# A change to a kernel

A Trainium2 kernel in raw Bass. Each change is traced through the code before it is run; then its result is given, and at the end why.

## The inputs

From the reference program:

~~~python
D_MODEL = 1024
BATCH = 1
SEQ = 1024
DEPTH = 2
DEC_BATCH = 8
DEC_SEQ = 16
PAST_LEN = 128
CHUNK = 64
N_A_LAYERS = DEPTH // 2
N_B_LAYERS = DEPTH - N_A_LAYERS
RET_HEADS = 4
RET_DK = D_MODEL // RET_HEADS
RET_DV = 2 * RET_DK
RET_QK_W = RET_HEADS * RET_DK
RET_VW = RET_HEADS * RET_DV
RET_IN = 2 * RET_QK_W + 2 * RET_VW
ROPE_BASE = 10000.0
FOX_HEADS = 8
FOX_KV_HEADS = 4
FOX_GROUP = FOX_HEADS // FOX_KV_HEADS
FOX_DH = 128
FOX_W = FOX_HEADS * FOX_DH
FOX_IN = 2 * FOX_W
KV_W = FOX_KV_HEADS * FOX_DH
KV_OUT = 2 * KV_W + FOX_HEADS
Q_BLOCK = 128
EPS = 1e-6
kernel_name = 'yoco_retention_fox_streaming_step'
F32 = jnp.float32
_drawn_inputs = setup_inputs
def setup_inputs(seed: int = 0) -> dict:
    key = jax.random.key(seed)
    ks = jax.random.split(key, 32)
    D = D_MODEL
    nrm = jax.random.normal
    s_d = D ** -0.5
    return {
        'x_prompt': nrm(ks[0], (BATCH, SEQ, D), F32),
        'x_sample': nrm(ks[1], (DEC_BATCH, DEC_SEQ, D), F32),
        'state_ret': 0.05 * nrm(ks[2], (N_A_LAYERS, DEC_BATCH, RET_HEADS, RET_DK, RET_DV), F32),
        'cache_k': nrm(ks[3], (DEC_BATCH, PAST_LEN, FOX_KV_HEADS, FOX_DH), F32),
        'cache_v': nrm(ks[4], (DEC_BATCH, PAST_LEN, FOX_KV_HEADS, FOX_DH), F32),
        'cache_logf': jax.nn.log_sigmoid(2.0 + nrm(ks[5], (DEC_BATCH, PAST_LEN, FOX_HEADS), F32)),
        'c_prompt': nrm(ks[6], (BATCH, D), F32),
        'c_sample': nrm(ks[7], (DEC_BATCH, D), F32),
        'a_norm_g': 1.0 + 0.02 * nrm(ks[8], (N_A_LAYERS, D), F32),
        'a_ada_w': 0.5 * s_d * nrm(ks[9], (N_A_LAYERS, D, 3 * D), F32),
        'a_ada_b': 0.02 * nrm(ks[10], (N_A_LAYERS, 3 * D), F32),
        'a_w_in': s_d * nrm(ks[11], (N_A_LAYERS, D, RET_IN), F32),
        'a_gn_g': 1.0 + 0.02 * nrm(ks[12], (N_A_LAYERS, RET_VW), F32),
        'a_w_out': (RET_VW ** -0.5) * nrm(ks[13], (N_A_LAYERS, RET_VW, D), F32),
        'kv_norm_g': 1.0 + 0.02 * nrm(ks[14], (D,), F32),
        'kv_ada_w': 0.5 * s_d * nrm(ks[15], (D, 2 * D), F32),
        'kv_ada_b': 0.02 * nrm(ks[16], (2 * D,), F32),
        'kv_w': s_d * nrm(ks[17], (D, KV_OUT), F32),
        'kv_fb': 2.0 + 0.1 * nrm(ks[18], (FOX_HEADS,), F32),
        'k_norm_g': 1.0 + 0.02 * nrm(ks[19], (FOX_DH,), F32),
        'b_norm_g': 1.0 + 0.02 * nrm(ks[20], (N_B_LAYERS, D), F32),
        'b_ada_w': 0.5 * s_d * nrm(ks[21], (N_B_LAYERS, D, 3 * D), F32),
        'b_ada_b': 0.02 * nrm(ks[22], (N_B_LAYERS, 3 * D), F32),
        'b_w_in': s_d * nrm(ks[23], (N_B_LAYERS, D, FOX_IN), F32),
        'b_q_norm_g': 1.0 + 0.02 * nrm(ks[24], (N_B_LAYERS, FOX_DH), F32),
        'b_w_out': (FOX_W ** -0.5) * nrm(ks[25], (N_B_LAYERS, FOX_W, D), F32),
    }
def setup_inputs(seed=0):
    import zlib
    import numpy as np
    out = dict(_drawn_inputs(seed))
    spreads = {}
    factors = {'cache_logf': 6.835,
     'a_gn_g': 8.0,
     'kv_norm_g': 2.98,
     'k_norm_g': 2.89,
     'b_norm_g': 8.0,
     'b_ada_b': 7.695,
     'b_q_norm_g': 8.0}
    for name, (base, spread) in spreads.items():
        noise = np.random.default_rng([zlib.crc32(name.encode()), seed]).standard_normal(out[name].shape)
        drawn = base * np.exp(spread * noise) if base else spread * noise
        out[name] = __import__('jax').numpy.asarray(drawn.astype(out[name].dtype))
    for name, factor in factors.items():
        out[name] = (out[name] * factor).astype(out[name].dtype)
    return out
~~~

## The kernel

This version passes the check below. Parts that the changes do not touch are left out, as marked.

~~~python
from contextlib import ExitStack, contextmanager
import numpy as np
import concourse.bass as bass
from concourse import mybir
F32 = mybir.dt.float32
F32R = mybir.dt.float32r
ALU = mybir.AluOpType
ACT = mybir.ActivationFunctionType
AX = mybir.AxisListType
P = 128
D = 1024
SEQ = 1024
DEC_BATCH, DEC_SEQ, PAST = 8, 16, 128
TOKENS = SEQ + DEC_BATCH * DEC_SEQ
TILES = TOKENS // P
PT = SEQ // P
RH, DK, DV = 4, 256, 512
VW = RH * DV
FH, KVH, DH = 8, 4, 128
KT = D // P
CW = 512
SUBS = 4
KS = KT // SUBS
NB3 = 384
# ... lines 25 to 27 left out
BR = 32
ROOM = 14976
AT_NF, AT_CK, AT_CKT, AT_NFS, AT_Q = 0, 1024, 5120, 6144, 8192
AT_LATE, AT_V, AT_K, AT_MASK = 9216, 11776, 14336, 14848
def tables():
    f = np.float32
    pos = np.concatenate([np.arange(SEQ), PAST + np.tile(np.arange(DEC_SEQ), DEC_BATCH)]).astype(f)
    half = DK // 2
# ... lines 36 to 64 left out
class Program:
    def __init__(self, nc, ctx, dram, table):
        self.nc, self.ctx, self.dram, self.table = nc, ctx, dram, table
        self.raw = self.sb("w_raw", [P, 2, KS, CW])
        with ExitStack() as below:
            below.enter_context(nc.sbuf_tensor("below_w", [P, KT * CW], F32))
            ada_0 = below.enter_context(nc.sbuf_tensor("ada_w0", [P, KT, CW], F32))
            below.enter_context(nc.sbuf_tensor("between_w", [P, KT * CW], F32))
# ... lines 73 to 78 left out
        self.hi_done = self.sem("w_hi_done")
        self.ident = self.sb("ident", [P, P])
# ... lines 81 to 83 left out
        self.cT = self.sb("cT", [P, KT, BR])
        self.mod_a = [self.sb(f"mod_a{m}", [P, KT, DEC_BATCH + 1]) for m in range(3)]
        self.mod_b = [self.sb(f"mod_b{m}", [P, KT, DEC_BATCH + 1]) for m in range(3)]
    def sb(self, name, shape, dt=F32):
        return self.ctx.enter_context(self.nc.sbuf_tensor(name, shape, dt))
    def sem(self, name):
        return self.ctx.enter_context(self.nc.semaphore(name))
# ... lines 91 to 130 left out
def split_hi(pr, act, chunk, slot, sub, gain=None):
    act.wait_ge(pr.raw_landed[sub % 2], chunk * (SUBS // 2) * 32 + (sub // 2 + 1) * 32)
    if gain is None:
        act.copy(pr.w_hi[:, slot, sub * KS:(sub + 1) * KS, :], pr.raw[:, sub % 2]).then_inc(pr.hi_done, 1)
        return
    for i in range(KS):
        k = sub * KS + i
        ins = act.activation(pr.w_hi[:, slot, k, :], pr.raw[:, sub % 2, i], ACT.Copy, scale=gain[:, k:k + 1])
    ins.then_inc(pr.hi_done, 1)
def split_lo(pr, dve, chunk, slot, sub, gain=None):
    dve.wait_ge(pr.hi_done, chunk * SUBS + sub + 1)
    if gain is None:
        dve.tensor_tensor(pr.w_lo[:, slot, sub * KS:(sub + 1) * KS, :], pr.raw[:, sub % 2],
                          pr.w_hi[:, slot, sub * KS:(sub + 1) * KS, :].bitcast(F32), ALU.subtract).then_inc(pr.raw_split, 1)
# ... lines 145 to 147 left out
        ins = dve.scalar_tensor_tensor(pr.w_lo[:, slot, k, :], pr.raw[:, sub % 2, i], gain[:, k:k + 1],
                                       pr.w_hi[:, slot, k, :].bitcast(F32), ALU.mult, ALU.subtract)
# ... lines 150 to 158 left out
def intake(pr, room, x_rows, weights, after):
    nc, dr = pr.nc, pr.dram
    ROT, RT = 4, 12
    CHUNKS = 8
    AHEAD = 4
    BLOCK = 2 * P
    hT_hi, hT_lo = pr.hT_hi, pr.hT_lo
    def tiles_of(c):
# ... lines 167 to 180 stand in the diff
        return t // 2 if t % 2 and t < 2 * SUBS else None
    with ExitStack() as ctx:
        sb = lambda n, s, dt=F32: ctx.enter_context(nc.sbuf_tensor(f"in_{n}", s, dt))
        ps = lambda n, s: ctx.enter_context(nc.psum_tensor(f"in_{n}", s, F32))
        sem = lambda n: pr.sem("in_" + n)
        x = room[:, 0:TILES * D]
        xv = x.rearrange("p (t d) -> p t d", t=TILES)
        xs, ht = (room[:, o:o + 2 * TOKENS].rearrange("p (a c) -> p a c", a=2) for o in (TILES * D, TILES * D + 2 * TOKENS))
        off = [0]
        def part_of_x(n):
            off[0] += n
            assert off[0] <= TILES * D
            return x[:, off[0] - n:off[0]]
# ... lines 194 to 210 stand in the diff
        ada_rows = view(room, TILES * D + 4 * TOKENS, CW)
        fold = view(room, TILES * D + 4 * TOKENS + CW, BR)
        stat = sb("stat", [P, 3, TILES])
# ... lines 214 to 227 stand in the diff
        stored = [sem(f"stored{s}") for s in range(4)]
        side_landed = [sem(f"side_landed{e}") for e in range(2)]
        side_tab, side_c_ready, side_used, rows_read = sem("side_tab"), sem("side_c_ready"), sem("side_used"), sem("rows_read")
        side_turned, side_mod, gate_stored = sem("side_turned"), sem("side_mod"), sem("gate_stored")
        VALUES = TILES * (CHUNKS - ROT)
        def low_done(m):
            return rotated, RT * ROT + m + 1
# ... lines 235 to 242 left out
        def _(sp):
            def side_load(q):
                for e in range(2):
# ... lines 246 to 250 left out
                    for h, (w, c0) in enumerate(halves):
                        sp.dma_start(side_w[e][:, 2 * h:2 * h + 2], w[k * P:(k + 1) * P, c0:c0 + 2 * CW].rearrange("p (j c) -> p j c", j=2)).then_inc(side_landed[e], 16)
            def ada_block(m):
                if m >= 2:
                    sp.wait_ge(*summed[m - 2])
                for e in range(2):
                    rows = slice(4 * e * P, 4 * (e + 1) * P)
                    for h in range(2):
# ... lines 259 to 264 stand in the diff
            sp.dma_start(c_rows[0:DEC_BATCH], dr["c_sample"]).then_inc(c_in, 16)
# ... lines 266 to 284 stand in the diff
                sp.dma_start(side_bias[rows, 0, :], dr[f"{m}_ada_b"][0:1, 4 * CW:6 * CW].rearrange("o (j c) -> (o j) c", c=CW)).then_inc(side_tab, 16)
            for r, m in ((1, "kv"), (2, "b")):
                sp.dma_start(side_bias[:, r, :], dr[f"{m}_ada_b"][0:1, 0:4 * CW].rearrange("o (j c) -> (o j) c", c=CW)).then_inc(side_tab, 16)
            for c in range(CHUNKS):
                for t in range(tiles_of(c)):
# ... lines 290 to 299 left out
        def _(pool):
            pool.wait_ge(*cleared)
            for h in range(2):
                src = dr["a_ada_b"][0:1, h * D:(h + 1) * D].rearrange("o (m c) -> o m c", m=4)
# ... lines 304 to 310 stand in the diff
                for m, g in ((1, "kv_norm_g"), (2, "b_norm_g")):
                    pool.dma_start(pr.norm_g[:, m, :], dr[g].rearrange("a (k p) -> p (a k)", p=P)).then_inc(bias_in, 16)
                pool.dma_start(pr.gn_g[:, :, :], dr["a_gn_g"].rearrange("a (n k p) -> p (a n) k", p=P, k=KT)).then_inc(bias_in, 16)
            for sub in range(2, SUBS):
                split_lo(pr, pool, 0, 0, sub)
            for c in range(CHUNKS):
# ... lines 317 to 323 stand in the diff
                        place = slice(t * P, (t + 1) * P), slice((c - ROT) * CW, (c - ROT + 1) * CW)
                        pool.wait_ge(evac, tile_no(c, t) + 1)
                        pool.dma_start(dr["v_hi"][place], ost[:, s, :]).then_inc(stored[s], 16)
                        pool.wait_ge(*low_done(TILES * (c - ROT) + t))
                        pool.dma_start(dr["v_lo"][place], ost[:, s + 1, :]).then_inc(stored[s + 1], 16)
                    if (c, t) == gates_at:
                        pool.wait_ge(rows_read, 1)
                        for j in range(4):
                            dst = dr["gate"][j // 2, :, (j % 2) * CW:(j % 2 + 1) * CW].rearrange("b (a c) -> b a c", a=4)
                            pool.dma_start(dst, side_rows[0][BR * j:BR * j + DEC_BATCH + 1]).then_inc(gate_stored, 16)
            pr.qk_stored = [(stored[s], 16 * (RT // 4)) for s in range(4)]
            pr.v_stored = [[(stored[s], 16 * (RT + (TILES * (h + 1) + 1 - s // 2) // 2)) for s in range(4)] for h in range(RH)]
            pr.intake_stored = pr.v_stored[-1]
            pr.intake_gates = [(gate_stored, 64)]
            pr.intake_free = [(side_used, 2 * len(slots)), (side_turned, 2), (side_mod, 2), (evac, tile_no(CHUNKS - 1, TILES - 1) + 1), low_done(VALUES - 1)]
        @block.scalar
        def _(act):
# ... lines 341 to 367 stand in the diff
                    s, use = slot_of(c, t)
                    at = (c, t + 2)
                    if at in slot_at:
                        q = slot_at[at]
# ... lines 372 to 383 stand in the diff
                            act.wait_ge(*low_done(m - 2))
                        dst = ost[:, s, :] if t == PT else ost[:, s, :].bitcast(F32R)
                        act.copy(dst, ps_o[:, bank(c, t), :]).then_inc(evac, 1)
                    i = split_at(c, t)
                    if i is not None:
                        split_hi(pr, act, c + 1, (c + 1) % 2, i)
        @block.tensor
        def _(pe):
            def ada(m):
                pe.wait_ge(ada_in[m % 2], 64 * (m // 2 + 1))
                if m:
                    pe.wait_ge(*mods_out[m - 1])
                for e in range(2):
                    for j in range(4):
                        ins = pe.matmul(ps_side[BR * j:BR * (j + 1), :], pr.cT[:, 4 * e + j, :], pr.ada[m % 2][:, 4 * e + j, :],
                                        start=e == 0, stop=e == 1, tile_position=(0, BR * j), skip_group_check=True)
                ins.then_inc(ada_done, 1)
            def fold_rows(m):
                pe.wait_ge(*rows_out[m])
# ... lines 403 to 420 stand in the diff
                                        start=k + m == 0, stop=k == KT - 1 and m == 2)
                else:
                    for m, (h, w) in enumerate(((hT_hi, pr.w_hi), (hT_hi, pr.w_lo), (hT_lo, pr.w_hi))):
                        ins = pe.matmul(ps_o[:, bank(c, t), :], h[:, k, t * P:(t + 1) * P], w[:, s, k, :],
                                        start=k + m == 0, stop=k == KT - 1 and m == 2)
                if k == KT - 1:
                    ins.then_inc(out_done, 1)
            def side_steps(q):
                r = q // 4
# ... lines 430 to 436 stand in the diff
                        pe.matmul(ps_side[BR * j:BR * (j + 1), :], sel_bias[:, j, :], side_bias[:, r, :],
                                  start=True, stop=True, tile_position=(0, BR * j), skip_group_check=True)
                pe.wait_ge(side_c_ready, q + 1)
                for e in range(2):
                    pe.wait_ge(side_landed[e], 32 * q + 32)
                    for j in range(4):
                        ins = pe.matmul(ps_side[BR * j:BR * (j + 1), :], side_c[:, q % 2, e, :], side_w[e][:, j, :],
                                        start=False, stop=True, tile_position=(0, BR * j), skip_group_check=True)
                    ins.then_inc(side_used, 1)
            def side_end(r):
                pe.wait_ge(rows_read, r + 1)
                if r == 2:
                    pe.wait_ge(side_mod, 1)
# ... lines 450 to 484 stand in the diff
                            pe.wait_ge(*low_done(n - RT * ROT - 3))
                    for k in range(KT):
                        products(c, t, k)
                    if (c, t) in slot_at:
                        side_steps(slot_at[c, t])
                    if (c, t) in end_at:
                        side_end(end_at[c, t])
        @block.vector
        def _(dve):
            def scaled_rows(g):
                part = slice(3 * g, 3 * g + 3)
                dve.wait_ge(*squared[g])
                dve.tensor_scalar(stat[:, 1, part], stat[:, 0, part], 1.0 / D, EPS, ALU.mult, ALU.add).then_inc(prepared, 1)
                dve.wait_ge(*root_of[g])
                dve.reciprocal(pr.rstd[:, part], stat[:, 2, part]).then_inc(prepared, 1)
                dve.wait_ge(*inverted[g])
                for t in range(3 * g, 3 * g + 3):
                    dve.tensor_scalar(xv[:, t], xv[:, t], pr.rstd[:, t:t + 1], None, ALU.mult).then_inc(prepared, 1)
            def rows(m):
# ... lines 504 to 506 left out
                dve.tensor_tensor(ada_rows, ps_side, ada_bias[:, m, :], ALU.add).then_inc(prepared, 1)
            def mods(m):
                dve.wait_ge(*folded[m])
                new = ps_side[:, 0:4 * BR].rearrange("p (a b) -> p a b", a=4)[:, :, 0:DEC_BATCH + 1]
                dve.tensor_copy(pr.mod_b[0][:, 2 * m:2 * m + 2, :], new[:, 0:2])
# ... lines 512 to 551 stand in the diff
            chain = Chain(dve, own)
            for c in range(CHUNKS):
                for t in range(tiles_of(c)):
                    i = split_at(c, t)
# ... lines 556 to 562 stand in the diff
                        x1, x2 = stage[:, s1, 0:NB3], stage[:, s2, 0:NB3]
                        co, si = cs[:, 0, n * NB3:(n + 1) * NB3], cs[:, 1, n * NB3:(n + 1) * NB3]
                        a, b = tmp[:, 0, 0:NB3], tmp[:, 1, 0:NB3]
# ... lines 566 to 568 left out
                        if m > 1:
                            dve.wait_ge(rotated, m - 1)
                        chain.link(dve.tensor_tensor(a, x1, co, ALU.mult))
                        chain.link(dve.tensor_tensor(b, x2, si, ALU.mult))
                        dve.tensor_tensor(ost[:, s1, 0:NB3], a, b, ALU.subtract).then_inc(rotated, 1)
                        dve.wait_ge(rotated, m)
                        chain.link(dve.tensor_tensor(a, x2, co, ALU.mult))
                        chain.link(dve.tensor_tensor(b, x1, si, ALU.mult))
                        dve.tensor_tensor(ost[:, s2, 0:NB3], a, b, ALU.add).then_inc(rotated, 1)
                    if c >= ROT:
                        (s, use), m = slot_of(c, t), TILES * (c - ROT) + t
                        dve.wait_ge(evac, tile_no(c, t) + 1)
                        dve.wait_ge(stored[s + 1], 16 * use)
                        dve.tensor_tensor(ost[:, s + 1, :].bitcast(F32R), ps_o[:, bank(c, t), :], ost[:, s, :], ALU.subtract).then_inc(rotated, 1)
                    if (c, t) in rows_at:
                        r = rows_at[c, t]
                        dve.wait_ge(side_used, 8 * (r + 1))
                        if r:
                            dve.wait_ge(rotated, RT * ROT)
                        dve.tensor_copy(side_rows[r], quarter(ps_side)).then_inc(rows_read, 1)
                    if (c, t) in end_at:
                        r = end_at[c, t]
                        dve.wait_ge(side_turned, r)
                        modulation(pr, dve, r, ps_t[:, 2, :]).then_inc(side_mod, 1)
                    if c and i is not None:
                        split_lo(pr, dve, c + 1, (c + 1) % 2, i)
def trunk(pr, room, x_rows, weights, after):
    nc, dr = pr.nc, pr.dram
# ... lines 597 to 603 left out
    hT_hi, hT_lo = pr.hT_hi, pr.hT_lo
# ... lines 605 to 608 left out
    with ExitStack() as ctx:
        sb = lambda n, s, dt=F32: ctx.enter_context(nc.sbuf_tensor(f"trunk_{n}", s, dt))
# ... lines 611 to 622 left out
        gate = at(9216, 2, D)
# ... lines 624 to 628 left out
        part = lambda o, n: pr.parts[:, o:o + n]
# ... lines 630 to 652 left out
        stat = sb("stat", [P, 3, T])
# ... lines 654 to 657 left out
        ps = ctx.enter_context(nc.psum_tensor("trunk_ps", [P, 8, 512], F32))
        PS_S, PS_O, PS_U, PS_STR, PS_T = 2, 3, 4, 6, 7
        STRIP = [(3, PS_S), (0, PS_U), (1, PS_U + 1), (2, PS_T)]
        ps_t = ps[:, 4:8, :].rearrange("p (a b) c -> p a b c", a=2)
# ... lines 662 to 676 left out
        x_in = [sem(f"x_in{i}") for i in range(4)]
        gate_in = [sem(f"gate_in{i}") for i in range(2)]
        tab_in, wf_in = sem("tab_in"), sem("wf_in")
        turned, hi_done, h_ready, scaled, shifted = sem("turned"), sem("hi_done"), sem("h_ready"), sem("scaled"), sem("shifted")
        xs_ready = sem("xs_ready")
        out_done, evac_dve, evac_act = sem("out_done"), sem("evac_dve"), sem("evac_act")
        added, squared, var, root, recip = sem("added"), sem("squared"), sem("var"), sem("root"), sem("recip")
# ... lines 684 to 705 left out
        pr.tail_in = pr.sem("tail_in")
# ... lines 707 to 925 left out
        def _(pe):
# ... lines 927 to 976 left out
            def strips(h, q):
# ... lines 978 to 991 left out
                for j, bank in STRIP:
                    part = slice(BR * j, BR * (j + 1))
# ... lines 994 to 1003 left out
            def turn(i):
                s = i // T
                if s == 0:
                    pe.wait_ge(o_in[i % 2], 16 * (i // 2 + 1))
                else:
                    pe.wait_ge(xs_ready, i - T + 1)
                if i >= 2:
                    if (i - 2) // T < 1:
                        pe.wait_ge(h_ready, i - 1)
                    else:
                        pe.wait_ge(scaled, i - 2 - T + 1)
                if s == 2 and i % T < 2:
                    pe.wait_ge(f_own, 3)
                if i < 2:
                    pe.wait_ge(strip_new, 16 * RH)
                    pe.wait_ge(half_ready, 2 * T)
                    pe.wait_ge(o_scaled, T * RH)
                for k in range(KT):
                    ins = pe.transpose(ps_t[:, i % 2, k // 4, (k % 4) * P:(k % 4 + 1) * P], rows[:, i % 2, k * P:(k + 1) * P], pr.ident[:, :])
                ins.then_inc(turned, 1)
# ... lines 1024 to 1112 left out
        def _(act):
# ... lines 1114 to 1116 left out
            def high(i):
                tok = slice((i % T) * P, (i % T + 1) * P)
                if i < T:
                    act.wait_ge(turned, i + 1)
                    act.copy(hT_hi[:, :, tok], k_of(i % 2)).then_inc(hi_done, 1)
                else:
                    act.wait_ge(shifted, i - T + 1)
                    act.copy(hT_hi[:, :, tok], z[:, :, :]).then_inc(hi_done, 1)
            def scaled_rows(i):
                t = i % T
                act.wait_ge(turned, i - 1)
                act.activation(rows[:, i % 2], x1[:, t], ACT.Copy, scale=stat[:, 2, t:t + 1]).then_inc(xs_ready, 1)
# ... lines 1129 to 1198 left out
        def _(pool):
            def shift(i):
                t, mod = i % T, i // T
                B = pr.mod_b[mod]
# ... lines 1203 to 1295 left out
        def _(dve):
# ... lines 1297 to 1351 left out
            def half_low(t, half):
                dve.wait_ge(half_hi, 2 * t + half + 1)
                part = slice(4 * half, 4 * half + 4)
                tok = slice(t * P, (t + 1) * P)
                dve.tensor_tensor(hT_lo[:, part, tok], ps[:, PS_T, :].rearrange("p (k c) -> p k c", c=P), hT_hi[:, part, tok].bitcast(F32), ALU.subtract).then_inc(half_ready, 1)
            def low(i):
                tok = slice((i % T) * P, (i % T + 1) * P)
                dve.wait_ge(hi_done, i + 1)
                src = k_of(i % 2) if i < T else z[:, :, :]
                dve.tensor_tensor(hT_lo[:, :, tok], src, hT_hi[:, :, tok].bitcast(F32), ALU.subtract).then_inc(h_ready, 1)
            def scale(i):
                t, mod = i % T, i // T
                A = pr.mod_a[mod]
# ... lines 1365 to 1411 left out
            for n in range(M0, N):
# ... lines 1413 to 1434 left out
                if j == NG + 3:
                    dve.wait_ge(squared, T + t + 1)
                    dve.tensor_scalar(stat[:, 0, t:t + 1], half_sums[:, 1, t:t + 1], half_sums[:, 0, t:t + 1], EPS, ALU.add, ALU.add).then_inc(var, 1)
                    dve.wait_ge(root, t + 1)
                    dve.reciprocal(stat[:, 2, t:t + 1], stat[:, 1, t:t + 1]).then_inc(recip, 1)
                if kinds[j] == "norm":
# ... lines 1441 to 1444 left out
                    dve.tensor_reduce(small[:, m % 2, 0, :], tmp[:, :].rearrange("p (h c) -> p h c", h=4), AX.X, ALU.add).then_inc(sums, 1)
                    dve.wait_ge(sums, m + 1)
                    dve.tensor_scalar(small[:, m % 2, 1, :], small[:, m % 2, 0, :], 1.0 / DH, EPS, ALU.mult, ALU.add).then_inc(head_var, 1)
# ... lines 1448 to 1454 left out
                    dve.tensor_tensor(os, ps[:, n % 4, :].rearrange("p (h c) -> p h c", h=4), r_, ALU.mult).then_inc(normed, 1)
# ... lines 1456 to 1458 left out
                    if which:
                        dve.scalar_tensor_tensor(os, os, DH ** -0.5, gb, ALU.mult, ALU.mult).then_inc(posted, 1)
                    else:
                        dve.tensor_tensor(os, os, gb, ALU.mult).then_inc(posted, 1)
                if j == D0 and t == 2:
                    dve.wait_ge(decay_in, 16 * 6)
                    dve.wait_ge(ones_set, 1)
                    dve.tensor_tensor_scan(neg_cum, ones, logf_rows[:, 0:SEQ], 0.0, ALU.mult, ALU.subtract).then_inc(summed[0], 1)
# ... lines 1467 to 1470 left out
                if j == D0 and t == 5:
                    dve.wait_ge(*new_done)
                    dve.tensor_scalar(decay_n, ps[0:FH, 6, 0:P], -1.0, None, ALU.mult).then_inc(new_out[0], 1)
# ... lines 1474 to 1484 left out
                if j == NG + 2 and t == 0:
                    dve.wait_ge(wf_split, 1)
                    dve.tensor_tensor(wf_parts[:, 2 * BR + KT * FH:2 * BR + 2 * KT * FH], wf[:, :], wf_parts[:, 2 * BR:2 * BR + KT * FH].bitcast(F32), ALU.subtract).then_inc(wf_split, 1)
def tail(pr, room):
    nc, dr = pr.nc, pr.dram
# ... lines 1490 to 1517 left out
    with ExitStack() as ctx:
        sb = lambda n, s, dt=F32: ctx.enter_context(nc.sbuf_tensor(f"tail_{n}", s, dt))
# ... lines 1520 to 1529 left out
        gate = view(room, AT_LATE + CW + D, D)
# ... lines 1531 to 1541 left out
        gate_s = sb("gate_s", [P, D])
        oT_hi, oT_lo = sb("oT_hi", [P, FH, P], F32R), sb("oT_lo", [P, FH, P], F32R)
        mx = sb("mx", [P, 3, 3])
        ps = ctx.enter_context(nc.psum_tensor("tail_ps", [P, 8, 512], F32))
# ... lines 1546 to 1553 left out
        gate_in, y_last = sem("gate_in"), sem("y_last")
# ... lines 1555 to 1569 left out
        def _(sp):
# ... lines 1571 to 1603 left out
                sp.wait_ge(sem_, count)
            load_gates(0)
# ... lines 1606 to 1616 stand in the diff
                            load_decay(order[s + 1])
                    if s and i in (1, 3):
# ... lines 1619 to 1630 left out
        def _(pe):
# ... lines 1632 to 1636 left out
            def turn(key):
                what, a, x = key
                bank = bank_of(key)
                if what == "q":
                    pe.wait_ge(*((pr.tail_in, pr.tail_n) if a == 0 else (q_in, 16 * a)))
                    src = [q[:, 4 * x + y] for y in range(4)]
                elif what == "k":
                    if a:
                        pe.wait_ge(k_in, 16 * a)
                    src = [k[:, y] for y in range(4)]
                elif what == "c":
                    src = [ck[:, a // 2, 4 * (a % 2) + y] for y in range(4)]
                elif what == "g":
                    pe.wait_ge(g_in[0], 16)
                    src = [g[:, 0, 4 * a + y] for y in range(4)]
                else:
                    pe.wait_ge(o_out, FH * (a - 1) + 4 * x + 4)
                    src = [o[:, 4 * x + y] for y in range(4)]
                for y in range(4):
                    ins = pe.transpose(ps[:, bank, y * P:(y + 1) * P], src[y], pr.ident[:, :])
                ins.then_inc(o_turned if what == "o" else x_turned, 1)
# ... lines 1658 to 1747 left out
        def _(act):
# ... lines 1749 to 1768 left out
            def high(s, x):
                e = s - 1
                if e:
                    act.wait_ge(end_done, 2 * e)
                part = oT_hi[:, 4 * x:4 * x + 4, :].rearrange("p a b -> p (a b)")
                if e == 0:
                    act.wait_ge(z_done, 2 * x + 2)
                    act.copy(part, tmp).then_inc(o_hi, 1)
                else:
                    act.wait_ge(o_turned, 2 * e + x + 1)
                    act.copy(part, ps[:, TURN + place["o", s, x] % 2, :]).then_inc(o_hi, 1)
            def exp(u):
                act.wait_ge(negm, u + 1)
                w = s_sb[:, u % 2, 0:blocks[u] * P]
                act.activation(w, w, ACT.Exp, bias=mx[:, u % 3, 0:1], scale=-1.0, accum_out=mx[:, u % 3, 1:2]).then_inc(p_done, 1)
# ... lines 1784 to 1807 left out
        def _(pool):
            for e in range(STEPS - 1):
                for c in range(2):
                    half = x1[:, c * CW:(c + 1) * CW]
# ... lines 1812 to 1817 left out
        def _(dve):
            def softmax(u):
# ... lines 1820 to 1822 left out
                low = mx[:, u % 3, 0:1]
# ... lines 1824 to 1874 left out
            def low_part(s, x):
                e = s - 1
                flat = lambda a: a[:, 4 * x:4 * x + 4, :].rearrange("p a b -> p (a b)")
# ... lines 1878 to 1911 left out
            for c in range(2):
                end_out_of(STEPS - 1, c, 0 if c else END)
                half = x1[:, c * CW:(c + 1) * CW]
# ... lines 1915 to 1917 left out
def build(nc, dram, table):
    with ExitStack() as ctx:
        pr = Program(nc, ctx, dram, table)
        dr = dram
        def x_rows(t):
            return dr["x_prompt"][t * P:(t + 1) * P, :] if t < PT else dr["x_sample"]
# ... lines 1924 to 1932 left out
        with ExitStack() as under:
            under.enter_context(nc.sbuf_tensor("under_room", [P, 4096], F32))
            pr.parts = under.enter_context(nc.sbuf_tensor("parts", [P, 4 * DV + 2 * DK + 2 * P], F32R))
        room = acts.enter_context(nc.sbuf_tensor("room", [P, ROOM], F32))
        with nc.Block() as pr.block:
            hidden = ExitStack()
            pr.hT_hi = hidden.enter_context(nc.sbuf_tensor("hT_hi", [P, KT, TOKENS], F32R))
            pr.hT_lo = hidden.enter_context(nc.sbuf_tensor("hT_lo", [P, KT, TOKENS], F32R))
# ... lines 1941 to 1985 left out
~~~

## The check

Each version is built for the chip and then run in the instruction-level simulator with its race detector on. The run must end, and the outputs must be finite and agree with the reference within bounds. A version can fail by a data race, a semaphore race, a deadlock, NaN or inf, wrong values, a read of memory that it has not written, or a refusal by the build. The simulator fills memory that was never written with NaN and refuses most reads of bytes that still belong to an earlier tile. The race detector takes semaphore waits and drains, with what follows from them, as order. Queue order serves between TensorE's matmuls and transposes, except in the row-tile case below; on another engine it does not order a compute instruction's write after an earlier compute instruction's read, whatever the distance. It also counts as data races, when nothing orders them, two engines on one PSUM bank and 32-partition quadrant, reads included; two matmuls from different row tiles of one tiling mode into one bank and quadrant; and two Pool instructions in which different Q7 cores both read or both write the same 16 partitions, the cores being counted from each operand's start partition. A wait on an engine's compute instruction covers its earlier compute instructions. Most reads of SBUF or PSUM bytes last written under another tensor's name are refused, padding included.

## Change 1, to the kernel above

~~~diff
--- before.py
+++ after.py
@@ -167,14 +167,18 @@
         return RT if c < ROT else TILES
     def tile_no(c, t):
         return RT * c + t if c < ROT else RT * ROT + TILES * (c - ROT) + t
+    def where(c, t):
+        return (t % 4 // 2, t // 4, t % 2) if c == 0 else (t // 6, t % 6 // 2, t % 2)
     def bank(c, t):
+        if c == 0 and t in (2 * AHEAD, 2 * AHEAD + 1):
+            return AHEAD + (t - 2 * AHEAD)
         return t % 4 if c < ROT else t % 3
     slots = [(0, 8), (1, 3), (1, 9), (2, 3), (2, 9), (3, 3), (3, 9), (4, 2), (4, 6), (5, 2), (5, 6), (6, 3)]
     slot_at = {at: q for q, at in enumerate(slots)}
     rows_at = {(c, t + 1): q // 4 for q, (c, t) in enumerate(slots) if q % 4 == 3}
     end_at = {(5, 0): 1, (6, 6): 2}
     gates_at = (4, 4)
-    early = [0, 1, 3, 4]
+    early = [2, 3, 4, 5]
     def split_at(c, t):
         if c == 0:
             return early.index(t) if t in early else None
@@ -194,17 +198,17 @@
         stage = part_of_x(4 * CW).rearrange("p (s c) -> p s c", s=4)
         ost = part_of_x(4 * CW).rearrange("p (s c) -> p s c", s=4)
         tmp = part_of_x(2 * CW).rearrange("p (s c) -> p s c", s=2)
-        cs_flat = part_of_x(2 * TOKENS)
-        cs = cs_flat.rearrange("p (s c) -> p s c", s=2)
+        spare = part_of_x(2 * TOKENS)
+        cs = xs
         side_bias = part_of_x(3 * CW)[0:4].rearrange("p (r c) -> p r c", r=3)
         sel_bias = part_of_x(4 * BR)[0:4].rearrange("p (j b) -> p j b", j=4)
         side_c = part_of_x(4 * BR).rearrange("p (s e b) -> p s e b", s=2, e=2)
-        side_w = [xs[:, :, :].rearrange("p a c -> p (a c)")[:, 0:4 * CW].rearrange("p (j c) -> p j c", j=4),
+        side_w = [spare[:, 0:4 * CW].rearrange("p (j c) -> p j c", j=4),
                   ht[:, :, :].rearrange("p a c -> p (a c)")[:, 0:4 * CW].rearrange("p (j c) -> p j c", j=4)]
         quarter = lambda a: a.rearrange("p (a c) -> p a c", a=4)
         side_rows = [stage[:, :, NB3:CW], quarter(tmp[:, 0, :]), quarter(tmp[:, 1, :])]
-        ps_t = ps("ps_t", [P, 3, 512])
-        ps_o = ps("ps_o", [P, 5, 512])
+        ps_o = ps("ps_o", [P, 8, 512])
+        ps_t = ps_o[:, 5:8, :]
         ps_side = ps_o[:, 4, :]
         ada_bias = xs[:, :, :].rearrange("p a c -> p (a c)")[:, 0:4 * CW].rearrange("p (m c) -> p m c", m=4)
         c_rows, c_silu = ht[0:BR, 0, 0:D], ht[0:BR, 1, 0:D]
@@ -214,14 +218,15 @@
         c_in, bias_in = sem("c_in"), sem("bias_in")
         x_in, ada_in = [sem(f"x_in{i}") for i in range(3)], [sem(f"ada_in{i}") for i in range(2)]
         rooted, ada_done, prepared = sem("rooted"), sem("ada_done"), sem("prepared")
-        square_of = [(rooted, n) for n in (2, 3, 4, 5, 7, 8, 9, 11, 12)]
+        square_of = [(rooted, n) for n in (2, 3, 4, 6, 7, 8, 10, 11, 12)]
         c_ready, squared = (rooted, 1), [(rooted, n) for n in (4, 8, 12)]
-        root_of = [(rooted, n) for n in (6, 10, 13)]
+        root_of = [(rooted, n) for n in (5, 9, 13)]
         c_turned = (ada_done, 1)
         summed, folded = [(ada_done, 2 * m + 2) for m in range(4)], [(ada_done, 2 * m + 3) for m in range(4)]
-        c_cleared, cleared, cT_ready, x_scaled = (prepared, 1), (prepared, 2), (prepared, 3), (prepared, 20)
-        meant, inverted = [(prepared, 5 * g + 6) for g in range(3)], [(prepared, 5 * g + 7) for g in range(3)]
-        rows_out, mods_out = [(prepared, n) for n in (4, 21, 23, 25)], [(prepared, n) for n in (5, 22, 24, 26)]
+        c_cleared, cleared, cT_ready = [(prepared, n) for n in (1, 2, 3)]
+        rows_out, mods_out = [(prepared, n) for n in (4, 11, 13, 15)], [(prepared, n) for n in (5, 12, 14, 16)]
+        meant, inverted, x_scaled = [(prepared, n) for n in (6, 17, 22)], [(prepared, n) for n in (7, 18, 23)], [(prepared, n) for n in (10, 21, 26)]
+        spans = [slice(0, 3 * P), slice(3 * P, TOKENS)]
         turned, ht_ready, hi_done, h_ready = sem("turned"), sem("ht_ready"), sem("hi_done"), sem("h_ready")
         samples_done, tab_landed = sem("samples_done"), sem("tab_landed")
         out_done, evac, rotated, own = sem("out_done"), sem("evac"), sem("rotated"), sem("own")
@@ -259,6 +264,9 @@
                         cols = slice(h * D + m * BLOCK, h * D + (m + 1) * BLOCK)
                         sp.dma_start(pr.ada[m % 2][:, 4 * e:4 * e + 4, h * BLOCK:(h + 1) * BLOCK],
                                      dr["a_ada_w"][rows, cols].rearrange("(k p) c -> p k c", p=P)).then_inc(ada_in[m % 2], 16)
+            def x_group(g):
+                for t in range(3 * g, 3 * g + 3):
+                    sp.dma_start(xv[:, t], x_rows(t)).then_inc(x_in[g], 16)
             chunks = weights + [after]
             ada_block(0)
             sp.wait_ge(*c_cleared)
@@ -266,19 +274,21 @@
             sp.dma_start(c_rows[DEC_BATCH:DEC_BATCH + 1], dr["c_prompt"]).then_inc(c_in, 16)
             sp.dma_start(pr.ident[:, :], pr.table["ident"]).then_inc(c_in, 16)
             sp.dma_start(fold, pr.table["fold"]).then_inc(c_in, 16)
-            for t in range(TILES):
-                sp.dma_start(xv[:, t], x_rows(t)).then_inc(x_in[t // 3], 16)
+            x_group(0)
             load_sub(pr, sp, chunks[0], 0, 0)
             load_sub(pr, sp, chunks[0], 0, 1)
             ada_block(1)
             ada_block(2)
+            x_group(1)
             load_sub(pr, sp, chunks[0], 0, 2)
             ada_block(3)
             load_sub(pr, sp, chunks[0], 0, 3)
+            x_group(2)
             load_parts(pr, sp, chunks[1], 1, 0)
-            sp.wait_ge(h_ready, KT)
+            sp.wait_ge(*rows_out[3])
             sp.dma_start(cs[:, 0], pr.table["cos"]).then_inc(tab_landed, 16)
             sp.dma_start(cs[:, 1], pr.table["sin"]).then_inc(tab_landed, 16)
+            sp.wait_ge(h_ready, 2 * KT)
             side_load(0)
             sp.dma_start(sel_bias[:, :, :], pr.table["sel_bias"].rearrange("p (j b) -> p j b", j=4)).then_inc(side_tab, 16)
             for m, rows in (("a", slice(0, 2)), ("b", slice(2, 4))):
@@ -304,7 +314,7 @@
                 pool.dma_start(ada_bias[0:DEC_BATCH + 1, :, h * BLOCK:(h + 1) * BLOCK], src.to_broadcast([DEC_BATCH + 1, 4, BLOCK])).then_inc(bias_in, 16)
             with nc.allow_non_contiguous_dma(reason="channel gains, once"):
                 pool.dma_start(pr.norm_g[:, 0, :], dr["a_norm_g"].rearrange("a (k p) -> p (a k)", p=P)).then_inc(bias_in, 16)
-            pool.wait_ge(*x_scaled)
+            pool.wait_ge(*x_scaled[0])
             for sub in range(2):
                 split_lo(pr, pool, 0, 0, sub)
             with nc.allow_non_contiguous_dma(reason="channel gains, once"):
@@ -317,7 +327,7 @@
                 for t in range(tiles_of(c)):
                     s, n = slot_of(c, t)
                     if c < ROT:
-                        part, col, half = t // 6, t % 6 // 2, t % 2
+                        part, col, half = where(c, t)
                         pool.wait_ge(rotated, 2 * (tile_no(c, t) // 2) + half + 1)
                         pool.dma_start(dr["qkT"][c * 4 + part * 2 + half, :, col * NB3:(col + 1) * NB3], ost[:, s, 0:NB3]).then_inc(stored[s], 16)
                     else:
@@ -341,27 +351,42 @@
             def squares(t):
                 if t % 3 == 0:
                     act.wait_ge(x_in[t // 3], 48)
-                if t >= 2:
-                    act.wait_ge(*square_of[t - 2])
-                act.activation(ps_o[:, 2 * (t % 2):2 * (t % 2) + 2, :], xv[:, t].rearrange("p (a c) -> p a c", a=2), ACT.Square, accum_out=stat[:, 0, t:t + 1]).then_inc(rooted, 1)
+                if t:
+                    act.wait_ge(*square_of[t - 1])
+                act.activation(ps_t[:, 1:3, :], xv[:, t].rearrange("p (a c) -> p a c", a=2), ACT.Square, accum_out=stat[:, 0, t:t + 1]).then_inc(rooted, 1)
             def root(g):
                 act.wait_ge(*meant[g])
                 act.activation(stat[:, 2, 3 * g:3 * g + 3], stat[:, 1, 3 * g:3 * g + 3], ACT.Sqrt).then_inc(rooted, 1)
             act.wait_ge(c_in, 64)
             act.activation(c_silu, c_rows, ACT.Silu).then_inc(rooted, 1)
-            for t in range(TILES):
+            def high(s, d):
+                act.wait_ge(ht_ready, KT * s + d + 1)
+                act.copy(hT_hi[:, d, spans[s]], ht[:, d % 2, spans[s]]).then_inc(hi_done, 1)
+            def evacuate(n):
+                act.wait_ge(out_done, n + 1)
+                act.copy(stage[:, n, 0:NB3], ps_o[:, n, 0:NB3]).then_inc(evac, 1)
+            for t in range(3):
                 squares(t)
-                if t in (3, 6):
-                    root(t // 3 - 1)
-            root(2)
+            root(0)
             for sub in range(2):
                 split_hi(pr, act, 0, 0, sub)
             for d in range(KT):
-                act.wait_ge(ht_ready, d + 1)
-                act.copy(hT_hi[:, d, :], ht[:, d % 2, :]).then_inc(hi_done, 1)
-                if d in (2, 4):
-                    split_hi(pr, act, 0, 0, 1 + d // 2)
-            act.wait_ge(h_ready, KT)
+                high(0, d)
+                if d in (3, 5):
+                    g = (d - 1) // 2
+                    split_hi(pr, act, 0, 0, 1 + g)
+                    squares(3 * g)
+                    squares(3 * g + 1)
+                if d in (4, 6):
+                    g = (d - 2) // 2
+                    squares(3 * g + 2)
+                    root(g)
+            high(1, 0)
+            for n in range(AHEAD):
+                evacuate(n)
+            for d in range(1, KT):
+                high(1, d)
+            act.wait_ge(h_ready, 2 * KT)
             for c in range(CHUNKS):
                 for t in range(tiles_of(c)):
                     n = tile_no(c, t)
@@ -372,12 +397,12 @@
                         if q >= 2:
                             act.wait_ge(side_used, 2 * (q - 1))
                         act.copy(side_c[:, q % 2, :, :], pr.cT[:, 2 * (q % 4):2 * (q % 4) + 2, :]).then_inc(side_c_ready, 1)
-                    act.wait_ge(out_done, n + 1)
-                    if c < ROT:
-                        if n >= 4:
-                            act.wait_ge(rotated, 2 * ((n - 4) // 2) + 2)
+                    if n >= AHEAD:
+                        act.wait_ge(out_done, n + 1)
+                    if c < ROT and n >= AHEAD:
+                        act.wait_ge(rotated, 2 * ((n - 4) // 2) + 2)
                         act.copy(stage[:, s, 0:NB3], ps_o[:, bank(c, t), 0:NB3]).then_inc(evac, 1)
-                    else:
+                    elif c >= ROT:
                         m = TILES * (c - ROT) + t
                         act.wait_ge(stored[s], 16 * use)
                         if m >= 2:
@@ -403,18 +428,19 @@
                 for a in range(4):
                     ins = pe.matmul(ps_side[:, a * BR:(a + 1) * BR], ada_rows[:, a * P:(a + 1) * P], fold, start=True, stop=True, skip_group_check=True)
                 ins.then_inc(ada_done, 1)
-            def turn(d):
+            def turn(s, d):
                 if d == 0:
-                    pe.wait_ge(*x_scaled)
-                else:
-                    pe.wait_ge(ht_ready, d)
-                for t in range(TILES):
-                    ins = pe.transpose(ps_t[:, t // 4, (t % 4) * P:(t % 4 + 1) * P], xv[:, t, d * P:(d + 1) * P], pr.ident[:, :])
+                    for g in ((0,), (1, 2))[s]:
+                        pe.wait_ge(*x_scaled[g])
+                if s + d:
+                    pe.wait_ge(ht_ready, KT * s + d)
+                for i in range((3, 6)[s]):
+                    ins = pe.transpose(ps_t[:, i // 4, (i % 4) * P:(i % 4 + 1) * P], xv[:, 3 * s + i, d * P:(d + 1) * P], pr.ident[:, :])
                 ins.then_inc(turned, 1)
             def products(c, t, k):
                 s = c % 2
                 if c < ROT:
-                    part, n, half = t // 6, t % 6 // 2, t % 2
+                    part, n, half = where(c, t)
                     w0 = part * DK + half * P
                     for m, (w, h) in enumerate(((pr.w_hi, hT_hi), (pr.w_hi, hT_lo), (pr.w_lo, hT_hi))):
                         ins = pe.matmul(ps_o[:, bank(c, t), 0:NB3], w[:, s, k, w0:w0 + P], h[:, k, n * NB3:(n + 1) * NB3],
@@ -430,7 +456,7 @@
                 if q % 4 == 0:
                     if r == 0:
                         pe.wait_ge(side_tab, 5 * 16)
-                        pe.wait_ge(*mods_out[3])
+                        pe.wait_ge(evac, 2 * AHEAD + 1)
                     else:
                         pe.wait_ge(rows_read, r)
                     for j in range(4):
@@ -450,35 +476,43 @@
                 for a in range(4):
                     ins = pe.transpose(ps_t[:, 2, a * P:(a + 1) * P], side_rows[r][:, a, :], pr.ident[:, :])
                 ins.then_inc(side_turned, 1)
-            def step(d):
-                pe.wait_ge(h_ready, d + 1)
+            def step(s, d):
+                pe.wait_ge(h_ready, KT * s + d + 1)
                 pe.wait_ge(pr.raw_split, d // KS + 1 + 2)
-                for t in range(AHEAD):
+                for t in range(AHEAD * s, AHEAD * (s + 1)):
+                    if s and d == 0:
+                        pe.wait_ge(evac, t - AHEAD + 1)
                     products(0, t, d)
             pe.wait_ge(*c_ready)
             for k in range(KT):
-                ins = pe.transpose(ps_t[:, 2, k * BR:(k + 1) * BR], c_silu[:, k * P:(k + 1) * P], pr.ident[0:BR, 0:BR])
+                ins = pe.transpose(ps_t[:, 0, k * BR:(k + 1) * BR], c_silu[:, k * P:(k + 1) * P], pr.ident[0:BR, 0:BR])
             ins.then_inc(ada_done, 1)
             pe.wait_ge(*cT_ready)
             ada(0)
             fold_rows(0)
             for m in range(4):
-                turn(2 * m)
+                turn(0, 2 * m)
                 if m:
-                    step(2 * m - 1)
-                turn(2 * m + 1)
+                    step(0, 2 * m - 1)
+                turn(0, 2 * m + 1)
                 if m < 3:
                     ada(m + 1)
-                step(2 * m)
+                step(0, 2 * m)
                 if m < 3:
                     fold_rows(m + 1)
-            step(KT - 1)
+            turn(1, 0)
+            step(0, KT - 1)
+            for d in range(KT):
+                if d + 1 < KT:
+                    turn(1, d + 1)
+                step(1, d)
             for c in range(CHUNKS):
                 pe.wait_ge(pr.raw_split, SUBS * c + SUBS + 2)
-                for t in range(AHEAD if c == 0 else 0, tiles_of(c)):
+                for t in range(2 * AHEAD if c == 0 else 0, tiles_of(c)):
                     n = tile_no(c, t)
                     if c < ROT:
-                        pe.wait_ge(evac, n - 3)
+                        if n > 2 * AHEAD + 1:
+                            pe.wait_ge(evac, n - 3)
                     else:
                         pe.wait_ge(evac, n - 2)
                         if n - RT * ROT >= 3:
@@ -512,40 +546,50 @@
                 for e in range(2):
                     ins = dve.tensor_scalar(pr.mod_a[0][:, 2 * m + e, :], new[:, 2 + e], 1.0, pr.norm_g[:, 0, 2 * m + e:2 * m + e + 1], ALU.add, ALU.mult)
                 ins.then_inc(prepared, 1)
-            def modulated(d):
+            def modulated(s, d):
                 z = ht[:, d % 2, :]
-                dve.wait_ge(turned, d + 1)
+                dve.wait_ge(turned, KT * s + d + 1)
                 dve.wait_ge(*mods_out[d // 2])
-                if d >= 2:
-                    dve.wait_ge(h_ready, d - 1)
+                if KT * s + d >= 2:
+                    dve.wait_ge(h_ready, KT * s + d - 1)
                 A, B = pr.mod_a[0], pr.mod_b[0]
+                flat = ps_t.rearrange("p a c -> p (a c)")
+                if s == 0:
+                    dve.tensor_scalar(z[:, spans[0]], flat[:, 0:3 * P], A[:, d, DEC_BATCH:], B[:, d, DEC_BATCH:], ALU.mult, ALU.add).then_inc(ht_ready, 1)
+                    return
                 smp = z[:, SEQ:TOKENS].rearrange("p (b s) -> p b s", b=DEC_BATCH)
                 per = [m[:, d, 0:DEC_BATCH].rearrange("p (b o) -> p b o", o=1).to_broadcast([P, DEC_BATCH, DEC_SEQ]) for m in (A, B)]
-                dve.tensor_tensor(smp, ps_t[:, 2, 0:P].rearrange("p (b s) -> p b s", b=DEC_BATCH), per[0], ALU.mult).then_inc(samples_done, 1)
-                dve.tensor_scalar(z[:, 0:SEQ].rearrange("p (a c) -> p a c", a=2), ps_t[:, 0:2, :], A[:, d, DEC_BATCH:], B[:, d, DEC_BATCH:], ALU.mult, ALU.add)
+                dve.tensor_tensor(smp, flat[:, 5 * P:6 * P].rearrange("p (b s) -> p b s", b=DEC_BATCH), per[0], ALU.mult).then_inc(samples_done, 1)
+                dve.tensor_scalar(z[:, 3 * P:SEQ], flat[:, 0:5 * P], A[:, d, DEC_BATCH:], B[:, d, DEC_BATCH:], ALU.mult, ALU.add)
                 dve.wait_ge(samples_done, d + 1)
                 dve.tensor_tensor(smp, smp, per[1], ALU.add).then_inc(ht_ready, 1)
-            def low(d):
-                dve.wait_ge(hi_done, d + 1)
-                dve.tensor_tensor(hT_lo[:, d, :], ht[:, d % 2, :], hT_hi[:, d, :].bitcast(F32), ALU.subtract).then_inc(h_ready, 1)
+            def low(s, d):
+                dve.wait_ge(hi_done, KT * s + d + 1)
+                dve.tensor_tensor(hT_lo[:, d, spans[s]], ht[:, d % 2, spans[s]], hT_hi[:, d, spans[s]].bitcast(F32), ALU.subtract).then_inc(h_ready, 1)
             dve.sem_inc(pr.raw_split, 2)
             dve.memset(c_rows, 0.0).then_inc(prepared, 1)
             dve.memset(ada_bias, 0.0).then_inc(prepared, 1)
             dve.wait_ge(*c_turned)
-            dve.tensor_copy(pr.cT[:, :, :], ps_t[:, 2, 0:KT * BR].rearrange("p (k b) -> p k b", k=KT)).then_inc(prepared, 1)
+            dve.tensor_copy(pr.cT[:, :, :], ps_t[:, 0, 0:KT * BR].rearrange("p (k b) -> p k b", k=KT)).then_inc(prepared, 1)
             rows(0)
             mods(0)
-            for g in range(3):
-                scaled_rows(g)
+            scaled_rows(0)
             for m in range(4):
-                modulated(2 * m)
-                low(2 * m)
-                modulated(2 * m + 1)
+                modulated(0, 2 * m)
+                low(0, 2 * m)
+                modulated(0, 2 * m + 1)
                 if m < 3:
                     rows(m + 1)
-                low(2 * m + 1)
+                low(0, 2 * m + 1)
                 if m < 3:
                     mods(m + 1)
+                if m in (2, 3):
+                    scaled_rows(m - 1)
+            modulated(1, 0)
+            for d in range(KT):
+                low(1, d)
+                if d + 1 < KT:
+                    modulated(1, d + 1)
             dve.wait_ge(pr.raw_split, SUBS + 2)
             dve.wait_ge(bias_in, 6 * 16)
             dve.wait_ge(tab_landed, 32)
@@ -556,7 +600,7 @@
                     if c == 0 and i is not None:
                         split_lo(pr, dve, c + 1, (c + 1) % 2, i)
                     if c < ROT and t % 2:
-                        n = t % 6 // 2
+                        n = where(c, t)[1]
                         m = tile_no(c, t)
                         dve.wait_ge(evac, m + 1)
                         (s1, u1), (s2, u2) = slot_of(c, t - 1), slot_of(c, t)
@@ -1606,11 +1650,12 @@
             load_gates(1)
             for sub in range(2, SUBS):
                 load_sub(pr, sp, pr.last_weight, C0 + 1, sub)
-            for b in range(DEC_BATCH):
-                sp.dma_start(gate_s[DEC_SEQ * b:DEC_SEQ * (b + 1), :], dr["gate"][1, b:b + 1, :].to_broadcast([DEC_SEQ, D])).then_inc(gate_in, 16)
-            sp.dma_start(gate[:, :], dr["gate"][1, DEC_BATCH:, :].to_broadcast([P, D])).then_inc(gate_in, 16)
             for s in range(STEPS):
                 for i in range(FH):
+                    if s == 0 and i == 6:
+                        for b in range(DEC_BATCH):
+                            sp.dma_start(gate_s[DEC_SEQ * b:DEC_SEQ * (b + 1), :], dr["gate"][1, b:b + 1, :].to_broadcast([DEC_SEQ, D])).then_inc(gate_in, 16)
+                        sp.dma_start(gate[:, :], dr["gate"][1, DEC_BATCH:, :].to_broadcast([P, D])).then_inc(gate_in, 16)
                     if i == (2 if s == 0 else 0) and s + 1 < STEPS:
                         load_values(order[s + 1])
                         if s:
~~~

### Trace

1. Hunks in order.
- `where`, `bank`, `early`: chunk 0 goes column by column, tiles 8 and 9 use banks 4 and 5, and chunk 1's splits move to t = 2..5.
- Views: `cs` moves to `xs`, `side_w[0]` to `spare`. `ps_t` becomes banks 5..7 of one 8-bank `ps_o`.
- `rooted` and `prepared` are renumbered, and `spans` is new.
- SP: x is loaded in three groups between weight loads. The tables wait on `rows_out[3]`.
- Pool: waits for `x_scaled[0]` only.
- ACT: squares go to banks 6 and 7. `high(s, d)` and `evacuate` are new, with squares and roots mixed into the d loop.
- PE: turns and steps come in two sections.
- DVE: `modulated` and `low` come in two sections, and `scaled_rows(1)` and `scaled_rows(2)` move inside the m loop.
- Tail: the `gate_s` and `gate` loads move into s = 0, i = 6.

2. `where` at c = 0: t = 0..3 gives column 0, parts 0, 0, 1, 1, halves 0, 1, 0, 1. t = 4..7 gives column 1 and t = 8..11 column 2. Column 0 is tokens 0..383, exactly tiles 0..2, so section 0 products read only `spans[0]`. Pool and DVE take the same `where`. The mapping agrees.

3. Does tile 8 in bank 4 meet the ada sums? The last reader there is `mods(3)` at `prepared` 16. `turn(1, 0)` waits for 21 and 26, earlier on PE. Tile 9 in bank 5 follows `modulated(1, 7)`, since `step(1, 7)` waits for `h_ready` 16. Side step 0 waits for `evac` 9, which is tile 8 copied out. Closed by `pe.wait_ge(evac, 2 * AHEAD + 1)`.

4. Squares on banks 6 and 7 against other users: section 0 turns put three transposes in bank 5 only (i // 4 = 0). Section 1 reaches bank 6, after `x_scaled[2]`, hence after square 8. Steps 0 use banks 0..3. No two engines meet.

5. `rooted` counts. Silu gives 1, squares 0..2 give 2..4, root 0 gives 5. At d = 3, squares 3 and 4 give 6 and 7. At d = 4, square 5 gives 8 and root 1 gives 9. At d = 5 come 10 and 11, at d = 6 come 12 and 13. `square_of`, `squared` and `root_of` match.

6. `prepared` counts in DVE order. Two memsets and cT reach 3. `rows(0)` and `mods(0)` give 4 and 5. `scaled_rows(0)` gives 6, 7 and then 8..10. m = 0 gives 11 and 12, m = 1 gives 13 and 14, and m = 2 gives `rows(3)` 15 and `mods(3)` 16. Then `scaled_rows(1)` gives 17..21, and at m = 3 `scaled_rows(2)` gives 22..26. The constants 17, 18, 21 and 22, 23, 26 match, so the numbering assumes exactly this order.

7. SP's progress into section 0. `ada_block(2)` waits for `summed[0]`, which PE reaches with `ada(0)`. `x_group(1)` follows, so squares 3..5 get their data. `ada_block(3)` needs `ada(1)`, issued after `turn(0, 1)`, which needs `ht_ready` 1 from `modulated(0, 0)`. The inside of `load_sub` is left out, but Pool's first splits need only `x_scaled[0]` = 10 and ACT's splits after `root(0)`. Nothing printed stops ACT before d = 4.

8. Do ACT and DVE stay compatible at the moved roots? ACT runs, in program order:
- d = 3: `high(0, 3)`, giving `hi_done` 4, then the split of sub 2 and squares 3 and 4.
- d = 4: `high(0, 4)`, giving `hi_done` 5. Then `g = (d - 2) // 2` is 1, so `squares(5)` and `root(1)`.
- d = 5: only now `high(0, 5)`, which would give `hi_done` 6.

`root(1)` opens with `act.wait_ge(*meant[g])`, that is, `prepared` >= 17.

9. Who supplies 17? By step 6, only the first `tensor_scalar` of `scaled_rows(1)`. On DVE at m = 2 the order is `modulated(0, 4)`, `low(0, 4)`, `modulated(0, 5)`, `rows(3)`, `low(0, 5)`, `mods(3)`, and then `if m in (2, 3): scaled_rows(m - 1)`. `low(0, 5)` opens with `dve.wait_ge(hi_done, KT * s + d + 1)`, which is 6.

10. Can `hi_done` reach 6 by another route? Its increments in this function come from `high` alone. `split_hi` raises `pr.hi_done`, created as `w_hi_done`, a different semaphore. Section 1's `high(1, 0)` comes later still on ACT. Can `prepared` reach 17 without `low(0, 5)`? All its other increments before that point add up to 15, with `rows(3)` last; `mods(3)` (16) is also behind `low(0, 5)`. An engine does not run past its own wait: the Trainium skill's PSUM page calls the ScalarE and VectorE queues strict FIFO.

11. So ACT waits at `root(1)` for `prepared` 17 with `hi_done` at 5, and DVE waits at `low(0, 5)` for `hi_done` 6 with `prepared` at 15. Each needs an instruction behind the other's wait. The cycle does not depend on timing. At d = 6, `root(2)` waits for 22, which is behind `low(0, 7)` and so behind `high(0, 7)`, giving the same cycle a second time. PE then stops at `step(0, 5)`, needing `h_ready` 6, and everything behind it follows.

12. Remaining places, briefly.
- `cs` over `ada_bias`: the load waits for `rows_out[3]`, after the last read of the biases.
- `evacuate` writes `stage`, the bytes of x tiles 0 and 1: `out_done` follows `turn(0, 7)` on PE, so those reads are over.
- Pool's earlier start still follows `dve.sem_inc(pr.raw_split, 2)`, because `prepared` 10 comes later on DVE.
- `modulated(1, d)` reads 640 columns over banks 5 and 6; the Trainium skill's advanced details page allows one instruction to read several PSUM banks.
- The tail's moved gate loads depend on lines left out, so their order is not judged.

13. Ranking: no race shows in the printed lines before the cycle, and the cycle is certain on every schedule, inside section 0 of the intake. The forecast is that the run never ends: ACT at `root(1)` and DVE at `low(0, 5)` wait on each other.

Verdict before the run: it deadlocks (chance of passing: 3 in 100).

### Result

The version deadlocked.

~~~text
DeadlockException: Deadlock detected!
simulate(): machine quiescent with 18 timeline(s) still parked — deadlock:
  core 0 I-100: parked on SemWait { wait: SyncWait { sync_type: semaphore, id: 102, ant_name: Some("raw_split"), wait_mode: sem_ge_imm, wait_value: Some(6), wait_reg: None }, receive_overhead_ns: 0 }
  core 0 I-1132: parked on SemWait { wait: SyncWait { sync_type: semaphore, id: 117, ant_name: Some("in_h_ready"), wait_mode: sem_ge_imm, wait_value: Some(6), wait_reg: None }, receive_overhead_ns: 12 }
  core 0 I-277: parked on SemWait { wait: SyncWait { sync_type: semaphore, id: 103, ant_name: Some("w_hi_done"), wait_mode: sem_ge_imm, wait_value: Some(4), wait_reg: None }, receive_overhead_ns: 35 }
  core 0 I-3518: parked on SemWait { wait: SyncWait { sync_type: semaphore, id: 116, ant_name: Some("in_hi_done"), wait_mode: sem_ge_imm, wait_value: Some(6), wait_reg: None }, receive_overhead_ns: 7 }
[cut]
~~~

## Trying a fix

Step 11 found this cycle: `in_hi_done` >= 6 is DVE at `low(0, 5)`, while ACT's `root(1)` needs `prepared` 17. `root(1)` must follow `high(0, 5)` yet precede square 6, which keeps `rooted` 9. `root(2)` likewise must follow `high(0, 7)`.

~~~diff
--- before.py
+++ after.py
@@ -373,4 +373,6 @@
             for d in range(KT):
                 high(0, d)
+                if d in (5, 7):
+                    root((d - 3) // 2)
                 if d in (3, 5):
                     g = (d - 1) // 2
@@ -381,5 +383,4 @@
                     g = (d - 2) // 2
                     squares(3 * g + 2)
-                    root(g)
             high(1, 0)
             for n in range(AHEAD):
~~~

`hi_done` 6 and 8 now precede the roots, so DVE can supply `prepared` 17 and 22. `rooted` keeps 9 and 13. The sub 3 split now waits behind `root(1)`, but `mods(3)` needs PE only through `step(0, 4)`, which uses sub 2, so no new cycle shows. The remaining risk is a second fault in the view moves, the left-out loads or the tail's later gate loads. Chance of passing: 80 in 100.

The patched version passed the check.

The run confirms that the cycle is gone and that no second fault showed in the simulator; the patched version was not run on a chip. The patch cures the fault. The "now" in the sentence on the sub 3 split is wrong: in change 1 that split and squares 6 and 7 already stood behind `root(1)`. On ACT the patch only puts `high(0, 5)` ahead of `root(1)` and `high(0, 7)` ahead of `root(2)`. Its "must follow" is true only while `scaled_rows(1)` and `scaled_rows(2)` stay whole and where they are on DVE: by the printed waits, raising `meant` ahead of `low(0, 5)` and `low(0, 7)`, with `prepared` renumbered, would also do.

## Why change 1 failed

A wait is met only if its increment can be reached without passing a wait that needs, directly or through other engines, something behind the waiter. The rule follows from the code's waits plus in-order queues, which the Trainium skill's PSUM page states for ScalarE and VectorE. Before the change, all roots preceded the d loop and all `scaled_rows` preceded `modulated`, so no root stood between two `high` calls. A chip would hang too (not run).

The trace in hindsight. Steps 8 to 11 decided it, and they hold. The second cycle of step 11, `root(2)` against `low(0, 7)`, is real in the code but was never reached; the patched version lacks it, because `root(2)` now follows `high(0, 7)`. Step 7 touched the left-out `load_sub`, and step 12 left the tail's gate loads unjudged. That the patched version passes settles those in the simulator only.

To carry over. When work is interleaved into loops on two or more engines, write their wait and increment orders side by side, and check that each awaited count is supplied before the supplier waits, directly or through other engines, on something behind the waiter. Counts that match in number can still form a cycle.
